# First-group expert weight loading, issue order of the first group's matmuls, and small router bookkeeping

A Trainium2 kernel in Tile, reviewed for correctness before it was run.

## The reference

~~~python
import math
import jax, jax.numpy as jnp
from jax import lax
import numpy as np
D_MODEL = 1024
BATCH = 1
SEQ = 256
DEPTH = 1
D_MIX = D_MODEL
D_MLSTM = D_MIX // 2
D_DIFF = D_MIX - D_MLSTM
ML_HEADS = 4
ML_HD = D_MLSTM // ML_HEADS
CONV_W = 4
CHUNK = 128
DA_HEADS = 4
DA_VD = D_DIFF // DA_HEADS
DA_QD = DA_VD // 2
Q_BLOCK = 128
REL_BUCKETS = 32
REL_MAX_DIST = 128
N_GROUPS = 4
EXP_PER_GROUP = 8
N_EXPERTS = N_GROUPS * EXP_PER_GROUP
TOP_K_FINE = 2
D_FF_EXP = 512
EPS = 1e-6
SUBLN_EPS = 1e-5
IN_COLS = 3 * D_MLSTM + 3 * D_DIFF
kernel_name = 'hybrid_mlstm_diffattn_hmoe'
def rmsnorm(x, g, eps=EPS):
    xf = x.astype(jnp.float32)
    y = xf * lax.rsqrt(jnp.mean(xf * xf, axis=-1, keepdims=True) + eps)
    return (y * g.astype(jnp.float32)).astype(x.dtype)
def head_layernorm(h, g):
    mu = jnp.mean(h, axis=-1, keepdims=True)
    var = jnp.mean(jnp.square(h - mu), axis=-1, keepdims=True)
    return (h - mu) * lax.rsqrt(var + EPS) * g.astype(jnp.float32)
def causal_conv(x, w, b):
    c = x.shape[-1]
    y = lax.conv_general_dilated(x, w[:, None, :].astype(x.dtype), window_strides=(1,),
                                 padding=[(CONV_W - 1, 0)],
                                 dimension_numbers=('NWC', 'WIO', 'NWC'),
                                 feature_group_count=c)
    return y + b.astype(x.dtype)
def mlstm_chunkwise(q, k, v, i_pre, logf):
    bsz, s, nh, d = q.shape
    nc = s // CHUNK
    def chunks(t):
        return t.reshape(bsz, nc, CHUNK, nh, d).transpose(1, 0, 3, 2, 4)
    def gchunks(t):
        return t.reshape(bsz, nc, CHUNK, nh).transpose(1, 0, 3, 2)
    tril = jnp.tril(jnp.ones((CHUNK, CHUNK), dtype=bool))
    def step(carry, xs):
        cmat, nvec, m = carry
        qc, kc, vc, ic, fc = xs
        b = jnp.cumsum(fc, axis=-1)
        inter = b + m[..., None]
        dmat = jnp.where(tril, b[..., :, None] - b[..., None, :] + ic[..., None, :], -jnp.inf)
        m_t = jnp.maximum(inter, jnp.max(dmat, axis=-1))
        w = jnp.exp(dmat - m_t[..., None]) * jnp.einsum('bhtd,bhsd->bhts', qc, kc)
        sp = jnp.exp(inter - m_t)
        num = sp[..., None] * jnp.einsum('bhtk,bhvk->bhtv', qc, cmat) + jnp.einsum('bhts,bhsv->bhtv', w, vc)
        den = sp * jnp.einsum('bhtk,bhk->bht', qc, nvec) + jnp.sum(w, axis=-1)
        h = num / jnp.maximum(jnp.abs(den), jnp.exp(-m_t))[..., None]
        b_end = b[..., -1]
        g = b_end[..., None] - b + ic
        m_new = jnp.maximum(b_end + m, jnp.max(g, axis=-1))
        wk = jnp.exp(g - m_new[..., None])
        decay = jnp.exp(b_end + m - m_new)
        c_new = decay[..., None, None] * cmat + jnp.einsum('bhs,bhsv,bhsk->bhvk', wk, vc, kc)
        n_new = decay[..., None] * nvec + jnp.einsum('bhs,bhsk->bhk', wk, kc)
        return (c_new, n_new, m_new), h
    init = (jnp.zeros((bsz, nh, d, d), jnp.float32), jnp.zeros((bsz, nh, d), jnp.float32),
            jnp.zeros((bsz, nh), jnp.float32))
    _, hs = lax.scan(step, init, (chunks(q), chunks(k), chunks(v), gchunks(i_pre), gchunks(logf)))
    return hs.transpose(1, 0, 3, 2, 4).reshape(bsz, s, nh, d)
def mlstm_group(c, v, z, conv_w, conv_b, w_mq, w_mk, w_mgate, b_mgate, m_norm_g, m_skip):
    bsz, s, _ = c.shape
    c_act = jax.nn.silu(causal_conv(c, conv_w, conv_b))
    ch = c_act.reshape(bsz, s, ML_HEADS, ML_HD)
    q = jnp.einsum('bshd,hde->bshe', ch, w_mq)
    k = jnp.einsum('bshd,hde->bshe', ch, w_mk)
    vh = v.reshape(bsz, s, ML_HEADS, ML_HD)
    gin = jnp.concatenate([q.reshape(bsz, s, -1), k.reshape(bsz, s, -1), v], axis=-1)
    gates = (gin @ w_mgate).astype(jnp.float32) + b_mgate.astype(jnp.float32)
    i_pre = gates[..., :ML_HEADS]
    logf = jax.nn.log_sigmoid(gates[..., ML_HEADS:])
    h = mlstm_chunkwise(q.astype(jnp.float32), (k * (ML_HD ** -0.5)).astype(jnp.float32),
                        vh.astype(jnp.float32), i_pre, logf)
    h = head_layernorm(h, m_norm_g.reshape(ML_HEADS, ML_HD)).reshape(bsz, s, D_MLSTM)
    h = h + m_skip.astype(jnp.float32) * c_act.astype(jnp.float32)
    o = jax.nn.sigmoid(z.astype(jnp.float32))
    return (o * h).astype(c.dtype)
def rel_bucket(qpos, kpos):
    n = jnp.maximum(qpos[:, None] - kpos[None, :], 0)
    max_exact = REL_BUCKETS // 2
    large = max_exact + (jnp.log(jnp.maximum(n, 1).astype(jnp.float32) / max_exact)
                         / math.log(REL_MAX_DIST / max_exact) * (REL_BUCKETS - max_exact)).astype(jnp.int32)
    large = jnp.minimum(large, REL_BUCKETS - 1)
    return jnp.where(n < max_exact, n, large)
def diff_attention(q, k, v, lam, rel_bias):
    bsz, s = q.shape[0], q.shape[1]
    nb = s // Q_BLOCK
    scale = DA_QD ** -0.5
    qb = jnp.moveaxis(q.reshape(bsz, nb, Q_BLOCK, DA_HEADS, 2, DA_QD), 1, 0)
    kpos = jnp.arange(s)
    def block(args):
        q_blk, bi = args
        qpos = bi * Q_BLOCK + jnp.arange(Q_BLOCK)
        bias = rel_bias[rel_bucket(qpos, kpos)].transpose(2, 0, 1).astype(jnp.float32)
        mask = kpos[None, :] <= qpos[:, None]
        logits = jnp.einsum('bqhcd,bkhcd->bchqk', q_blk, k).astype(jnp.float32) * scale + bias[None, None]
        p = jax.nn.softmax(jnp.where(mask, logits, -jnp.inf), axis=-1)
        a = p[:, 0] - lam * p[:, 1]
        return jnp.einsum('bhqk,bkhd->bqhd', a.astype(v.dtype), v)
    out = lax.map(block, (qb, jnp.arange(nb)))
    return jnp.moveaxis(out, 0, 1).reshape(bsz, s, DA_HEADS, DA_VD)
def hier_moe(h, w_rg, b_rg, w_re, b_re, w_eg, w_eu, w_ed):
    bsz, s, d = h.shape
    t = h.reshape(-1, d)
    lg = (t @ w_rg).astype(jnp.float32) + b_rg.astype(jnp.float32)
    pg = jax.nn.softmax(lg, axis=-1)
    _, g_idx = lax.top_k(lg, 1)
    pg_sel = jnp.take_along_axis(pg, g_idx, axis=-1)
    le = jnp.einsum('nd,dge->nge', t, w_re).astype(jnp.float32) + b_re.astype(jnp.float32)
    le_sel = jnp.take_along_axis(le, g_idx[:, :, None], axis=1)[:, 0]
    top_v, top_i = lax.top_k(le_sel, TOP_K_FINE)
    pw = jax.nn.softmax(top_v, axis=-1)
    eid = g_idx * EXP_PER_GROUP + top_i
    gates = jnp.sum(jax.nn.one_hot(eid, N_EXPERTS, dtype=jnp.float32) * (pg_sel * pw)[..., None], axis=1)
    gates = gates.astype(t.dtype)
    out = jnp.zeros_like(t)
    for e in range(N_EXPERTS):
        hid = jax.nn.silu(t @ w_eg[e]) * (t @ w_eu[e])
        out = out + gates[:, e:e + 1] * (hid @ w_ed[e])
    return out.reshape(bsz, s, d)
def setup_inputs(seed: int = 0) -> dict:
    key = jax.random.key(seed)
    ks = jax.random.split(key, 32)
    f32 = jnp.float32
    def nrm(k, shape, sc):
        return jax.random.normal(k, shape, f32) * sc
    L = DEPTH
    b_i = nrm(ks[7], (L, ML_HEADS), 0.1)
    b_f = jnp.linspace(3.0, 6.0, ML_HEADS, dtype=f32)[None, :] + nrm(ks[8], (L, ML_HEADS), 0.01)
    return {
        'x': nrm(ks[0], (BATCH, SEQ, D_MODEL), 1.0),
        'w_in': nrm(ks[1], (L, D_MODEL, IN_COLS), D_MODEL ** -0.5),
        'conv_w': nrm(ks[2], (L, CONV_W, D_MLSTM), CONV_W ** -0.5),
        'conv_b': nrm(ks[3], (L, D_MLSTM), 0.01),
        'w_mq': nrm(ks[4], (L, ML_HEADS, ML_HD, ML_HD), ML_HD ** -0.5),
        'w_mk': nrm(ks[5], (L, ML_HEADS, ML_HD, ML_HD), ML_HD ** -0.5),
        'w_mgate': nrm(ks[6], (L, 3 * D_MLSTM, 2 * ML_HEADS), 0.1 * (3 * D_MLSTM) ** -0.5),
        'b_mgate': jnp.concatenate([b_i, b_f], axis=-1),
        'm_norm_g': 1.0 + nrm(ks[9], (L, D_MLSTM), 0.02),
        'm_skip': 1.0 + nrm(ks[10], (L, D_MLSTM), 0.02),
        'lambda_qk': nrm(ks[11], (L, 4, DA_QD), 0.1),
        'da_norm_g': 1.0 + nrm(ks[12], (L, DA_VD), 0.02),
        'rel_bias': nrm(ks[13], (REL_BUCKETS, DA_HEADS), 0.2),
        'w_out': nrm(ks[14], (L, D_MIX, D_MODEL), D_MIX ** -0.5),
        'norm1_g': 1.0 + nrm(ks[15], (L, D_MODEL), 0.02),
        'norm2_g': 1.0 + nrm(ks[16], (L, D_MODEL), 0.02),
        'w_rg': nrm(ks[17], (L, D_MODEL, N_GROUPS), D_MODEL ** -0.5),
        'b_rg': nrm(ks[18], (L, N_GROUPS), 0.01),
        'w_re': nrm(ks[19], (L, D_MODEL, N_GROUPS, EXP_PER_GROUP), D_MODEL ** -0.5),
        'b_re': nrm(ks[20], (L, N_GROUPS, EXP_PER_GROUP), 0.01),
        'w_eg': nrm(ks[21], (L, N_EXPERTS, D_MODEL, D_FF_EXP), D_MODEL ** -0.5),
        'w_eu': nrm(ks[22], (L, N_EXPERTS, D_MODEL, D_FF_EXP), D_MODEL ** -0.5),
        'w_ed': nrm(ks[23], (L, N_EXPERTS, D_FF_EXP, D_MODEL), D_FF_EXP ** -0.5),
        'normf_g': 1.0 + nrm(ks[24], (D_MODEL,), 0.02),
    }
def reference(x, w_in, conv_w, conv_b, w_mq, w_mk, w_mgate, b_mgate, m_norm_g, m_skip,
              lambda_qk, da_norm_g, rel_bias, w_out, norm1_g, norm2_g, w_rg, b_rg, w_re, b_re,
              w_eg, w_eu, w_ed, normf_g):
    bsz, s, _ = x.shape
    splits = [D_MLSTM, 2 * D_MLSTM, 3 * D_MLSTM, 3 * D_MLSTM + D_DIFF, 3 * D_MLSTM + 2 * D_DIFF]
    for l in range(DEPTH):
        lam_init = 0.8 - 0.6 * math.exp(-0.3 * l)
        h = rmsnorm(x, norm1_g[l])
        proj = h @ w_in[l]
        c, vm, z, qd, kd, vd = jnp.split(proj, splits, axis=-1)
        y_m = mlstm_group(c, vm, z, conv_w[l], conv_b[l], w_mq[l], w_mk[l], w_mgate[l], b_mgate[l],
                          m_norm_g[l], m_skip[l])
        lq = lambda_qk[l].astype(jnp.float32)
        lam = jnp.exp(jnp.dot(lq[0], lq[1])) - jnp.exp(jnp.dot(lq[2], lq[3])) + lam_init
        y_d = diff_attention(qd.reshape(bsz, s, DA_HEADS, 2, DA_QD), kd.reshape(bsz, s, DA_HEADS, 2, DA_QD),
                             vd.reshape(bsz, s, DA_HEADS, DA_VD), lam, rel_bias)
        y_d = (rmsnorm(y_d, da_norm_g[l], SUBLN_EPS) * (1.0 - lam_init)).reshape(bsz, s, D_DIFF)
        x = x + jnp.concatenate([y_m, y_d.astype(x.dtype)], axis=-1) @ w_out[l]
        h2 = rmsnorm(x, norm2_g[l])
        x = x + hier_moe(h2, w_rg[l], b_rg[l], w_re[l], b_re[l], w_eg[l], w_eu[l], w_ed[l])
    return rmsnorm(x, normf_g)
_drawn_inputs = setup_inputs
def setup_inputs(seed=0):
    import zlib
    import numpy as np
    out = dict(_drawn_inputs(seed))
    spreads = {}
    factors = {'conv_b': 3.477,
     'm_norm_g': 13.716,
     'm_skip': 27.27,
     'da_norm_g': 11.427,
     'b_rg': 15.374,
     'b_re': 20.548,
     'normf_g': 8.111,
     'norm2_g': 5.242}
    for name, (base, spread) in spreads.items():
        noise = np.random.default_rng([zlib.crc32(name.encode()), seed]).standard_normal(out[name].shape)
        drawn = base * np.exp(spread * noise) if base else spread * noise
        out[name] = __import__('jax').numpy.asarray(drawn.astype(out[name].dtype))
    for name, factor in factors.items():
        out[name] = (out[name] * factor).astype(out[name].dtype)
    return out
~~~

## The kernel before

This version passed the check below.

Parts that the change does not touch are left out, as marked.

~~~python
import math
from contextlib import ExitStack, nullcontext
import numpy as np
import concourse.bass as bass
import concourse.tile as tile
from concourse import mybir
from concourse._compat import with_exitstack
F32 = mybir.dt.float32
BF16 = mybir.dt.bfloat16
F32R = mybir.dt.float32r
I32 = mybir.dt.int32
U32 = mybir.dt.uint32
AF = mybir.ActivationFunctionType
OP = mybir.AluOpType
AX = mybir.AxisListType
P = 128
S = 256
NT = 2
D = 1024
KD = 8
H = 4
NE = 32
NR = 40
NG = 4
EPG = 8
FF = 512
CAP = 64
NEG = -1.0e30
BIG = 1.0e4
EPS = 1e-6
SUB_EPS = 1e-5
LAM_INIT = 0.2
SET_EXP_LN = "natural_log_exp_and_others"
NWA, NWB, NWZ = 6, 11, 6
NPJ = 4
NST = 4
NWARM, NW1, NW2, NW3, NW5 = 9, 2, 10, 4, (8, 4, 4, 3)
NL = 3
A_ID, A_COL, A_N = 0, 128, 128 + 53
R_CW, R_CB, R_MN, R_MS, R_DA, R_N1, R_N2, R_NF = 0, 16, 20, 24, 28, 29, 37, 45
B_IO, B_N2, B_CAP, B_KM, B_KC, B_KEEP = 0, 64, 72, 104, 136, 176
B_TRI, B_ONE, B_IG, B_WR, B_RB, B_N = 176, 304, 432, 464, 784, 824
N_FIX, N_PAIRED = 4, 12
M_WQ, M_WK, M_WG, M_SEL, M_BG, M_BKT, M_REL, M_LAM, M_MASK, M_N = 0, 512, 1024, 1408, 1444, 1445, 1829, 1833, 2089, 2345
# ... lines 45 to 92 left out
def kernel_body(ctx: ExitStack, tc: tile.TileContext,
                       x, w_in, w_out, w_eg, w_eu, w_ed, pack_a, pack_b, pack_m, out, dbg=None):
    nc = tc.nc
    V, A, G, T, SY = nc.vector, nc.scalar, nc.gpsimd, nc.tensor, nc.sync
    PS = bass.MemoryType.PSUM
    def dap(t, off, ap):
        return bass.AP(tensor=t.tensor, offset=t.offset + off, ap=ap)
    cp = ctx.enter_context(tc.tile_pool(name="cp", bufs=1, side="left"))
    wa = ctx.enter_context(tc.tile_pool(name="wa", bufs=NWA, side="left"))
    dr = ctx.enter_context(tc.tile_pool(name="dr", bufs=1, space=bass.MemoryType.DRAM))
    bx = ExitStack()
    p1, p2, p3, p4 = (bx.enter_context(tc.tile_pool(name=f"p{i}", bufs=1, side="left")) for i in range(1, 5))
    bj, bz = ExitStack(), ExitStack()
    psj = bj.enter_context(tc.tile_pool(name="psj", bufs=1, space=PS, side="left"))
    px = bz.enter_context(tc.tile_pool(name="px", bufs=1, side="right"))
    pc = bz.enter_context(tc.tile_pool(name="pc", bufs=1, side="right"))
    pz = bz.enter_context(tc.tile_pool(name="pz", bufs=1, side="right"))
    py = bz.enter_context(tc.tile_pool(name="py", bufs=1, side="right"))
    ps = bz.enter_context(tc.tile_pool(name="ps", bufs=1, space=PS, side="right"))
    A.preload_act_table_set(SET_EXP_LN)
    warm = cp.tile([P, P], BF16, name="warm")
    V.memset(warm, 1.0)
    ca = cp.tile([P, A_N], F32, name="ca")
    cb = cp.tile([P, B_KEEP], F32, name="cb")
    R1 = py.tile([P, S], F32, name="R1")
    cr = py.tile([P, B_N - B_KEEP], F32, name="cr")
    cm = p1.tile([P, M_MASK], F32, name="cm")
    mask = p2.tile([P, S], F32, name="mask")
    xs = p4.tile([P, NT, D], F32, name="xs")
# ... lines 122 to 127 left out
    def pj():
        return psj.tile([P, 512], F32, name="pj", tag="pj", bufs=NPJ)
    def pm():
        return ps.tile([P, 512], F32, name="pm", tag="pm", bufs=8 - NPJ)
    def t4(shape, dt=F32, name="t4"):
        return p1.tile(shape, dt, name=name, tag="t4", bufs=2)
    behind = [None, None]
    def rstd_of(ss, n, scale, eps, tag="rs"):
        v, r, y = (cp.tile([P, n], F32, name=tag + c, tag=tag + c, bufs=2 if tag == "rs" else 1) for c in "vry")
        o = cp.tile([P, n], F32, name=tag + "o", tag=tag + "o", bufs=6 if tag == "rs" else 1)
# ... lines 138 to 151 left out
    def w_half():
        return wa.tile([P, 4, 512], F32, name="w", tag="w")
    def keep_warm(n, pw, after=None):
        wide = warm[:, None, :].to_broadcast([P, 4, P])
        for _ in range(n):
# ... lines 157 to 162 left out
    NIN = 3 * D
# ... lines 164 to 184 left out
    hH = p3.tile([P, KD, S], F32R, name="hH")
    hL = p3.tile([P, KD, S], F32R, name="hL")
    ss1 = p4.tile([P, NT], F32, name="ss1")
    def two(k):
        return [(pz, px)[k % 2].tile([P, 512], F32R, name=n, tag=n, bufs=NST // 2) for n in ("wh", "wl")]
    def split(raw, to):
        wh, wl = to
        with tc.high_priority():
            A.activation(wh, raw, AF.Copy)
            V.tensor_tensor(wl, raw, wh.bitcast(F32), op=OP.subtract)
# ... lines 195 to 206 left out
    def proj_T(c0, behind={}):
        o = [pj() for _ in range(2)]
        for k2 in range(4):
            if c0 == 0:
                x_T(k2)
            for k in (2 * k2, 2 * k2 + 1):
                wh, wl = split(blocks[c0][k // 4][:, k % 4], two(k))
                with tc.issue_after(behind[k].ins) if k in behind else nullcontext():
                    for m in range(4):
                        om = o[m // 2][:, (m % 2) * S:(m % 2 + 1) * S]
# ... lines 217 to 219 left out
                        T.matmul(om, wh[:, cs], hL[:, k], start=False, stop=False, skip_group_check=True)
                        T.matmul(om, wl[:, cs], hH[:, k], start=False, stop=(k == KD - 1), skip_group_check=True)
        return [o[m // 2][:, (m % 2) * S:(m % 2 + 1) * S] for m in range(4)]
    def proj_tok(c0):
        o = [pj() for _ in range(NT)]
        for k in range(KD):
            wh, wl = split(blocks[c0][k // 4][:, k % 4], two(k))
            for t in range(NT):
                ts = slice(t * P, (t + 1) * P)
                T.matmul(o[t], hH[:, k, ts], wh, start=(k == 0), stop=False)
                T.matmul(o[t], hL[:, k, ts], wh, start=False, stop=False)
                T.matmul(o[t], hH[:, k, ts], wl, start=False, stop=(k == KD - 1))
        return o
    cpad = t4([P, H, S + 3], name="cpad")
    V.memset(cpad[:, :, 0:3], 0.0)
    cT = pc.tile([P, H, S], F32, name="cT")
# ... lines 236 to 241 left out
    with tc.high_priority():
        pt = pm()
        T.matmul(pt[:H, :384], cm[:33, M_REL:M_REL + H], cm[:33, M_BKT:M_BKT + 384], start=True, stop=True)
        brow = p1.tile([H, 384], F32, name="brow")
        V.tensor_copy(brow, pt[:H, :384])
        bdr = dr.tile([H, P, 384], F32, name="bdr")
        SY.dma_start(bdr, brow[:, None, :].to_broadcast([H, P, 384]))
        bt = p2.tile([P, H, S], F32, name="bt")
        SY.dma_start(bt, bass.AP(tensor=bdr.tensor, offset=bdr.offset + 127, ap=[[383, P], [P * 384, H], [1, S]]))
    for h in range(H):
        V.tensor_tensor(cpad[:, h, 3:], o[h], R1, op=OP.mult)
# ... lines 253 to 264 left out
    ld = p4.tile([P, 2], F32, name="ld")
    lp = p1.tile([P, 2, 64], F32, name="lp")
# ... lines 267 to 269 left out
    nlam = p4.tile([P, 1], F32, name="nlam")
    V.tensor_tensor(nlam, ld[:, 1:2], ld[:, 0:1], op=OP.subtract)
    V.tensor_scalar(nlam, nlam, -LAM_INIT, None, op0=OP.add)
    va = p2.tile([P, NT, H, P + 1], F32, name="va")
# ... lines 274 to 278 left out
    qk = p2.tile([P, H, 2, S], F32, name="qk")
    qT, kT = qk[:, :, 0], qk[:, :, 1]
    for h in range(H):
        pq = pm()
        T.matmul(pq[:, :S], cm[:, M_WQ + h * P:M_WQ + (h + 1) * P], cT[:, h], start=True, stop=True)
        T.matmul(pq[:, S:], cm[:, M_WK + h * P:M_WK + (h + 1) * P], cT[:, h], start=True, stop=True)
        (V.tensor_copy if h % 2 else A.copy)(qk[:, h], pq.rearrange("p (i s) -> p i s", i=2))
    vT = t4([P, H, S], name="vT")
    for h2 in range(2):
# ... lines 288 to 292 left out
    pg = pm()
    for n, src in enumerate((vT, qT, kT)):
        for j in range(4):
            c = (8, 0, 4)[n] + j
            T.matmul(pg[32 * j:32 * (j + 1), :S], cm[:, M_WG + 32 * c:M_WG + 32 * (c + 1)], src[:, j],
                     start=(n == 0), stop=(n == 2))
    gp = p1.tile([P, S], F32, name="gp")
# ... lines 300 to 302 left out
    def gt(name):
        return p1.tile([4, S], F32, name=name)
    gi, gf, ga, bb, mm = (gt(n) for n in ("gi", "gf", "ga", "bb", "mm"))
    lf, ones_r = ga, one[:4, 0:1].to_broadcast([4, S])
    nm = p1.tile([4, S], F32, name="nm")
    nmH, nmL = (p2.tile([4, S], F32R, name=n) for n in ("nmH", "nmL"))
    id4 = p2.tile([4, 4], F32R, name="id4")
# ... lines 310 to 316 left out
    aa = p1.tile([4, 2, S], F32, name="aa")
# ... lines 318 to 328 left out
    ac = p4.tile([P, 2, NT, H], F32, name="ac")
    V.tensor_copy(ac, pt[:, :16].rearrange("p (i t h) -> p i t h", i=2, t=NT))
    enm = p4.tile([P, NT, H], F32, name="enm")
    A.activation(enm, ac[:, 1], AF.Exp, scale=-1.0)
    qdT = p2.tile([P, H, S], F32, name="qdT")
    kdT = p2.tile([P, H, S], F32, name="kdT")
# ... lines 335 to 340 left out
    for h in range(H):
        V.tensor_tensor(kdT[:, h], o[h], R1, op=OP.mult)
    Es, pe = [], None
    for h in range(H):
        pM = pm()
        for n in (nmH, nmL):
            with nullcontext() if pe is None else tc.issue_after(pe.ins):
                pe = T.matmul(pM[:, :S], id4[:, h:h + 1].to_broadcast([4, P]), n, start=(n is nmH), stop=(n is nmL))
        E = p2.tile([P, S + P], F32, name="E", tag="E", bufs=H)
        V.scalar_tensor_tensor(E[:, :S], pM[:, :S], ac[:, 0, 0, h:h + 1], mask, op0=OP.add, op1=OP.add)
# ... lines 351 to 353 left out
    vd = p3.tile([P, NT, 512], F32, name="vd")
    o = proj_tok(2560)
    wo = []
    for j in range(2):
        for kk in (1, 0):
            w = w_half()
            SY.dma_start(w, dap(w_out, kk * 4 * P * D + j * 512, [[D, P], [P * D, 4], [1, 512]]))
            wo.append(w)
    for t in range(NT):
        A.activation(vd[:, t], o[t], AF.Copy, scale=r1[:, t:t + 1])
    hn = py.tile([P, NT, H, P + 1], F32, name="hn", tag="hn")
    st6 = p4.tile([P, H, NT, 6], F32, name="st6")
    mv = p4.tile([P, H, NT, 2], F32, name="mv")
    r_h = p4.tile([P, H, NT], F32, name="r_h")
    v_h = p4.tile([P, H, NT], F32, name="v_h")
    yH = pz.tile([P, KD, S], F32R, name="yH")
    yL = pz.tile([P, KD, S], F32R, name="yL")
    tq = (slice(0, P), slice(P, P + S))
    mx = p4.tile([P, H, 2, NT], F32, name="mx")
    sm_ = p4.tile([P, H, 2, NT], F32, name="sm_")
    sr = p4.tile([P, H, 2, NT], F32, name="sr")
    ls = []
    for h in range(H):
        l = p4.tile([P, 2, S + P], F32, name="l", tag="l", bufs=H)
# ... lines 378 to 399 left out
    sd = p4.tile([P, H, NT], F32, name="sd")
    pos, po_ends = [], []
    for h in range(H):
# ... lines 403 to 415 left out
        for t in range(NT):
            A.activation(p4.tile([P, P], F32, name="sq2", tag="sq2", bufs=2), po[:, t * P:(t + 1) * P], AF.Square,
# ... lines 418 to 423 left out
    for h in range(H):
        W = Es[h]
        pv = pj()[:, :NT * (P + 1)].rearrange("p (t d) -> p t d", t=NT)
        T.matmul(pv[:, 0], W[:, :P], va[:, 0, h], start=True, stop=True)
        T.matmul(pv[:, 1], W[:, P:S], va[:, 0, h], start=True, stop=False)
        T.matmul(pv[:, 1], W[:, S:], va[:, 1, h], start=False, stop=True)
        (V.tensor_copy if h % 2 else A.copy)(hn[:, :, h], pv)
        for t in range(NT):
            V.bn_stats(st6[:, h, t], hn[:, t, h, :P])
# ... lines 433 to 482 left out
    zs = pc.tile([P, H, S], F32, name="zs")
# ... lines 484 to 490 left out
    for h in range(H):
        tm = py.tile([P, S], F32, name="tm", tag="tm", bufs=2)
# ... lines 493 to 496 left out
    pacc = ctx.enter_context(tc.tile_pool(name="pacc", bufs=1, space=PS, side="left", reuse_waits="tile"))
    acc = [[pacc.tile([P, 512], F32, name=f"acc{j}{t}") for t in range(NT)] for j in range(2)]
# ... lines 499 to 502 left out
    wbs = [ctx.enter_context(tc.tile_pool(name=f"wb{i}", bufs=1, side="left", reuse_waits="tile"))
           for i in range(NWB)]
    xc = ctx.enter_context(tc.tile_pool(name="xc", bufs=1, side="left", reuse_waits="tile"))
    ss2 = py.tile([P, NT, 4], F32, name="ss2")
    trib = py.tile([P, P], BF16, name="trib")
    V.tensor_copy(trib, cr[:, B_TRI - B_KEEP:B_ONE - B_KEEP])
    px1 = bz.enter_context(tc.tile_pool(name="px1", bufs=1, side="right", reuse_waits="tile"))
    x1c = xc.tile([P, NT, KD, P], F32, name="x1c")
    wr = cr[:, B_WR - B_KEEP:B_RB - B_KEEP].rearrange("p (k n) -> p k n", k=KD)
    wrg = py.tile([P, KD, NR], F32, name="wrg")
    V.tensor_tensor(wrg, wr, ca[:, A_COL + R_N2:A_COL + R_N2 + KD, None].to_broadcast([P, KD, NR]), op=OP.mult)
    pl, pw = pm(), pm()
    def keep_x1(j, after):
        with tc.issue_after(after.ins):
            for t in range(NT):
                A.copy(x1c[:, t, :, j * 64:(j + 1) * 64],
                       acc[j][t].rearrange("p (q k) -> p k q", k=KD))
    cols = ((0, 512), (512, 256), (768, 256))
    for b, (c0, nc_) in enumerate(cols):
# ... lines 522 to 524 left out
        if b == 1:
            rooms = [[v[:, i:i + 256] for v in room] for room in (two(0), two(0)) for i in (0, 256)]
        for n, k in enumerate((4, 5, 6, 7, 0, 1, 2, 3) if b else (4, 5, 0, 1, 2, 3, 6, 7)):
            wh, wl = split(wo[2 * j + 1 - k // 4][:, k % 4, cs], rooms[n % 4] if b else two(n))
            for t in range(NT):
                ts = slice(t * P, (t + 1) * P)
                T.matmul(po[t], yH[:, k, ts], wh, start=False, stop=False, skip_group_check=True)
                T.matmul(po[t], yL[:, k, ts], wh, start=False, stop=False, skip_group_check=True)
                T.matmul(po[t], yH[:, k, ts], wl, start=False, stop=(n == KD - 1), skip_group_check=True)
        for i in range(c0 // 256, (c0 + nc_) // 256):
            last = i == 3
            po = [acc[j][t][:, i % 2 * 256:(i % 2 + 1) * 256] for t in range(NT)]
            x1 = px1.tile([P, NT, 256], F32, name="x1", tag="x1", bufs=2)
            for t in range(NT):
                (A.copy if t else V.tensor_copy)(x1[:, t], po[t])
            for t in range(NT):
                sq = py.tile([P, 256], BF16, name="tm", tag="tm", bufs=2)
                if last and t == 0:
                    V.tensor_tensor_reduce(out=sq, in0=x1[:, t], in1=x1[:, t], scale=1.0, scalar=0.0, op0=OP.mult,
                                           op1=OP.add, accum_out=ss2[:, t, i:i + 1])
                else:
                    A.activation(sq, x1[:, t], AF.Square, accum_out=ss2[:, t, i:i + 1])
            if i == 0:
                xT2 = py.tile([P, 2, 2, S], F32, name="x1T", tag="hn")
            x1T = xT2[:, i % 2]
            for m in range(2):
                if m == 0 or b:
                    pt = pm()
                    first = m
                for t in range(NT):
                    c = (m - first) * S + t * P
                    pe = T.transpose(pt[:, c:c + P], x1[:, t, m * P:(m + 1) * P], ident)
                if m == 1 or b:
                    ev = (A.copy if m else V.tensor_copy)(x1T[:, first:m + 1].rearrange("p j s -> p (j s)"),
                                                          pt[:, :(m + 1 - first) * S])
            if last:
                keep_warm(NW1, pw, pe)
            for t in range(NT):
                for m in range(2):
                    pe = T.matmul(pl[:, (2 * i + t) * NR:(2 * i + t + 1) * NR], x1T[:, m, t * P:(t + 1) * P],
                                  wrg[:, 2 * i + m], start=(m == 0), stop=(m == 1))
            pv = pl[:, 2 * i * NR:2 * (i + 1) * NR].rearrange("p (t n) -> p t n", t=NT)
            if i == 0:
                lg = py.tile([P, NT, NR], F32, name="lg")
                V.tensor_copy(lg, pv)
            elif not last:
                V.tensor_tensor(lg, lg, pv, op=OP.add)
            if i == 1:
                keep_x1(0, ev)
    keep_warm(NW2, pw, pe)
    if dbg is not None:
        for j in range(2):
            for t in range(NT):
                SY.dma_start(dap(dbg, t * P * D + j * 512, [[D, P], [1, 512]]), x1[j][:, t])
    def sm(name, n, dt=F32, pool=py):
        return pool.tile([P, NT, n], dt, name=name)
    s2 = sm("s2", 1)
    V.tensor_reduce(s2, ss2, axis=AX.X, op=OP.add)
    r2 = rstd_of(s2.rearrange("p t o -> p (t o)"), NT, 1.0 / D, EPS)
    keep_x1(1, behind[0])
    for t in range(NT):
        V.scalar_tensor_tensor(lg[:, t], lg[:, t], r2[:, t:t + 1], cr[:, B_RB - B_KEEP:], op0=OP.mult, op1=OP.add)
    for t in range(NT):
        V.scalar_tensor_tensor(lg[:, t], pv[:, t], r2[:, t:t + 1], lg[:, t], op0=OP.mult, op1=OP.add)
    def top8(name, v):
        v8, i8 = sm(name + "v", 8), sm(name + "i", 8, U32)
        for t in range(NT):
            V.max(out=v8[:, t], in_=v[:, t])
        for t in range(NT):
            V.max_index(out=i8[:, t], in_max=v8[:, t], in_values=v[:, t])
        return v8, i8
    lgg = lg[:, :, :NG]
    vg, ig = top8("g", lg[:, :, :8])
    gm = vg[:, :, 0:1]
    le = sm("le", NE)
    V.tensor_tensor(le, cr[:, None, B_IG - B_KEEP:B_WR - B_KEEP].to_broadcast([P, NT, NE]), ig[:, :, 0:1].to_broadcast([P, NT, NE]),
                    op=OP.not_equal)
    V.scalar_tensor_tensor(le, le, NEG, lg[:, :, 8:], op0=OP.mult, op1=OP.add)
    v8, i8 = top8("e", le)
    oh2 = py.tile([P, NT, 2, NE], BF16, name="oh2")
    V.tensor_tensor(oh2, iota[:, None, None, :NE].to_broadcast([P, NT, 2, NE]),
                    i8[:, :, 0:2, None].to_broadcast([P, NT, 2, NE]), op=OP.is_equal)
    oh = sm("oh", NE, BF16, cp)
    pr_ = pm()
    for i in range(2):
        T.matmul(pr_[:, :NE], trib, oh2[:, 0, i], start=(i == 0), stop=(i == 1))
    for i in range(2):
        T.matmul(pr_[:, NE:2 * NE], warm, oh2[:, 0, i], start=(i == 0), stop=False)
    for i in range(2):
        pe = T.matmul(pr_[:, NE:2 * NE], trib, oh2[:, 1, i], start=False, stop=(i == 1))
    keep_warm(NW3, pw, pe)
    V.tensor_tensor(oh, oh2[:, :, 0], oh2[:, :, 1], op=OP.add)
    rk = sm("rk", NE)
    V.tensor_scalar(rk, oh, -BIG, BIG, op0=OP.mult, op1=OP.add)
    V.tensor_tensor(rk, rk, pr_[:, :2 * NE].rearrange("p (t e) -> p t e", t=NT), op=OP.add)
    eg, pgs, ew, w12, wt = sm("eg", NG), sm("pgs", 1), sm("ew", 1), sm("w12", 2), sm("wt", NE)
    V.tensor_tensor(eg, lgg, gm.to_broadcast([P, NT, NG]), op=OP.subtract)
    A.activation(eg, eg, AF.Exp)
    V.tensor_reduce(pgs, eg, axis=AX.X, op=OP.add)
    V.tensor_tensor(ew, v8[:, :, 1:2], v8[:, :, 0:1], op=OP.subtract)
    A.activation(ew, ew, AF.Exp)
    V.scalar_tensor_tensor(w12[:, :, 0:1], ew, 1.0, pgs, op0=OP.add, op1=OP.mult)
    V.reciprocal(w12[:, :, 0:1], w12[:, :, 0:1])
    V.tensor_tensor(w12[:, :, 1:2], w12[:, :, 0:1], ew, op=OP.mult)
    w2 = py.tile([P, NT, 2, NE], F32, name="w2")
    G.tensor_tensor(w2, oh2, w12[:, :, :, None].to_broadcast([P, NT, 2, NE]), op=OP.mult)
    G.tensor_tensor(wt, w2[:, :, 0], w2[:, :, 1], op=OP.add)
    X = cp.tile([P, NT, 2, NE], F32, name="X")
    rw = cp.tile([P, NT, N_FIX + 1], F32, name="rw")
    V.tensor_copy(X[:, :, 0], rk)
    for t in range(NT):
        A.copy(rw[:, t, 0:1], r2[:, t:t + 1])
        G.tensor_scalar(X[:, t, 1], wt[:, t], r2[:, t:t + 1], None, op0=OP.mult)
        G.tensor_copy(rw[:, t, 1:], X[:, t, 1, :N_FIX])
    bz.close()
    wzs = [ctx.enter_context(tc.tile_pool(name=f"wz{i}", bufs=1, side="right", reuse_waits="tile"))
           for i in range(NWZ - 1)]
    mp = ctx.enter_context(tc.tile_pool(name="mp", bufs=1, side="right", reuse_waits="tile"))
    psm = ctx.enter_context(tc.tile_pool(name="psm", bufs=4, space=PS, side="right", reuse_waits="tile"))
    def pmm():
        return psm.tile([P, 512], F32, name="pmm", tag="pmm", bufs=4)
    pgu = po2 = pmm
    wzs.append(ctx.enter_context(tc.tile_pool(name="wzl", bufs=1, side="right", reuse_waits="tile")))
    order = [wa] + wbs[:7] + [wa] + wbs[7:9] + [wa] + wbs[9:] + [wa] + wzs[:2] + [wa] * 2 + wzs[2:]
    count, loaded = [0], [None]
    pairs = [range(j, j + 2) for j in range(N_FIX, N_PAIRED, 2)]
    fours = [range(j, j + 4) for j in range(N_PAIRED, NE, 4)]
    groups = [range(N_FIX)]
    for i, js in enumerate(fours):
        groups += pairs[i:i + 1] + [js]
    LAST = len(groups) - 1
    assert sum(map(len, groups)) == NE and len(groups[LAST]) == 4
    def slot():
        w = order[count[0] % len(order)].tile([P, 4, 512], F32, name="w", tag="w")
        count[0] += 1
        return w.rearrange("p a b -> p (a b)")
    def load_w(src, rows, hf):
        w = [slot() for _ in rows]
        for i, v in enumerate(w):
            o = hf * 2048
            if isinstance(rows[i], int):
                r = dap(src, rows[i] * D * FF + o, [[4096, P], [1, 2048]])
            else:
                if isinstance(rows[i], bass.AP):
                    rows[i] = SY.value_load(rows[i], min_val=0, max_val=NE - 1)
                r = of_expert(src, rows[i])[:, o:o + 2048]
            loaded[0] = SY.dma_start(v, r)
        return w
    def load_by_columns(src, rows):
        w = [[slot() for _ in rows] for _ in range(2)]
        for hf, k0, k1, j in ((0, 0, 2, 0), (1, 0, 2, 0), (0, 0, 2, 1), (1, 0, 1, 1), (1, 1, 2, 1)):
            for v, e in zip(w[hf], rows):
                at = [a.rearrange("p (k c) -> p k c", k=2)[:, k0:k1, j * 512:(j + 1) * 512]
                      for a in (v, of_expert(src, e)[:, hf * 2048:(hf + 1) * 2048])]
                with tc.issue_after(loaded[0].ins):
                    loaded[0] = SY.dma_start(*at)
        return w
    def of_expert(src, e):
        return src.rearrange("o e d f -> (o e) (d f)")[bass.ds(e, 1)].rearrange("e (p n) -> (e p) n", p=P)
    def slots(n, G_, rw_):
        m = rw_.shape[2]
        pt = pmm()
        for t in range(NT):
            T.transpose(pt[:n, t * P:(t + 1) * P], G_[:, t], ident)
        for t in range(NT):
            T.matmul(pt[:n, S:S + m], G_[:, t], rw_[:, t], start=(t == 0), stop=(t == NT - 1))
        S_ = mp.tile([P, S], F32R, name="S_", tag="S_", bufs=2)
        rg = mp.tile([P, 2], F32, name="rg", tag="rg", bufs=2)
        V.tensor_copy(S_[:n], pt[:n, :S])
        V.tensor_copy(rg[:n], pt[:n, S:S + 2])
        for i in range(1, m - 1):
            c = slice(i * P // (m - 1), (i + 1) * P // (m - 1))
            V.tensor_copy(rg[c, 1:2], pt[c, S + 1 + i:S + 2 + i])
        return S_, rg[:, 1:2], rg[:, 0:1]
    def gather(n, G_, xg=None, per=4, ks=range(KD)):
        if xg is None:
            xg = mp.tile([P, KD, P], F32, name="xg", tag="xg", bufs=1)
        for k0 in ks[::per]:
            px_ = pmm()
            for i in range(per):
                for t in range(NT):
                    T.matmul(px_[:, i * P:i * P + n], x1c[:, t, k0 + i], G_[:, t], start=(t == 0), stop=(t == NT - 1))
            V.tensor_tensor(xg[:, k0:k0 + per, :n], px_.rearrange("p (k s) -> p k s", k=4)[:, :per, :n],
                            cb[:, B_N2 + k0:B_N2 + k0 + per, None].to_broadcast([P, per, n]), op=OP.mult)
        return xg
    def free(i):
        w = order[(count[0] + i) % len(order)].tile([P, 4, 512], F32, name="w", tag="w")
        return w.rearrange("p a b -> p (a b)")
    def hidden(n, sg_, pu_, gs, to=None):
        hid = mp.tile([P, 512], F32R, name="oH", tag="oH", bufs=1).bitcast(F32).rearrange("p (k s) -> p k s", k=4)
# ... lines 715 to 719 left out
        hT = mp.tile([P, 512], F32R, name="oL", tag="oL", bufs=1).bitcast(F32) if to is None else to
# ... lines 721 to 723 left out
    def halves(n, oj):
        oH = mp.tile([P, 512], F32R, name="oH", tag="oH", bufs=1)
        oL = mp.tile([P, 512], F32R, name="oL", tag="oL", bufs=1)
# ... lines 727 to 733 left out
    def one_hot(js):
        n, cap = len(js), P // len(js)
        r = (X if js[0] < N_FIX else Xs)[:, :, 0, js[0]:js[0] + n, None]
        Gm = mp.tile([P, NT, n, cap], F32, name="Gm", tag="Gm", bufs=1)
        V.tensor_tensor(Gm, iota[:, None, None, :cap].to_broadcast([P, NT, n, cap]),
                        r.to_broadcast([P, NT, n, cap]), op=OP.is_equal)
        return Gm
    def prep(g):
        js = groups[g]
        Gm = one_hot(js).rearrange("p t e c -> p t (e c)")
        if js[0] < N_FIX:
            r = rw
        elif js[0] < N_PAIRED:
            r = rw2[:, :, (js[0] - N_FIX) // 2]
        else:
            r = rw4[:, :, (js[0] - N_PAIRED) // 4]
        return gather(P, Gm), *slots(P, Gm, r)
    def load(g):
        ws = {}
        src = {"g": w_eg, "u": w_eu, "d": w_ed}
        js = groups[g]
        rows = list(js) if js[0] < N_FIX else [permi[0:1, j:j + 1] for j in js]
        for n_, hf in [(n_, hf) for hf in range(2) for n_ in "gu"] + [("d", 0), ("d", 1)] if g == 0 else \
                [(n_, hf) for n_ in "gud" for hf in range(2)]:
            if g < LAST or n_ != "d":
                for i, w in enumerate(load_w(src[n_], rows, hf)):
                    ws[n_, i, hf] = w
        if g == LAST:
            for hf, w_ in enumerate(load_by_columns(w_ed, rows)):
                for i, w in enumerate(w_):
                    ws["d", i, hf] = w
        return ws
    up_end, down_end = [None], [None]
    def up(ws, n_, xg, p_=None, ks=range(KD)):
        if p_ is None:
            p_ = pgu()
        n = len(ws) // 6
        cap = P // n
        for k in ks:
            for i in range(n):
                k4 = k % 4
                up_end[0] = T.matmul(p_[i * cap:(i + 1) * cap], xg[:, k, i * cap:(i + 1) * cap],
                         ws[n_, i, k // 4][:, k4 * FF:(k4 + 1) * FF], start=(k == 0), stop=(k == KD - 1))
        return p_
    def gate(ws, xg, rs, sg_=None, p_=None):
        if sg_ is None:
            sg_ = mp.tile([P, FF], F32R, name="oL", tag="oL", bufs=1).bitcast(F32)
        A.activation(sg_, up(ws, "g", xg) if p_ is None else p_, AF.Silu, scale=rs[:, :1])
        return sg_
    def down(ws, hT, ojs, ks=range(4), js=range(2)):
        n = len(ws) // 6
        cap = P // n
        for k in ks:
            for j in js:
                for i in range(n):
                    c0 = (k % 2) * D + j * 512
                    down_end[0] = T.matmul(ojs[j][i * cap:(i + 1) * cap], hT[:, k, i * cap:(i + 1) * cap],
                             ws["d", i, k // 2][:, c0:c0 + 512], start=(k == 0), stop=(k == 3))
        return ojs
    Xs = mp.tile([P, NT, 2, NE], F32, name="Xs")
    rw2 = mp.tile([P, NT, (N_PAIRED - N_FIX) // 2, 3], F32, name="rw2")
    rw4 = mp.tile([P, NT, (NE - N_PAIRED) // 4, 5], F32, name="rw4")
    permf = mp.tile([P, NE], F32, name="permf")
    permi = mp.tile([P, NE], I32, name="permi")
    ext = mp.tile([P, NE], F32, name="ext")
    beg = mp.tile([P, NE], F32, name="beg")
    nov = mp.tile([P, 1], I32, name="nov")
    ctr = mp.tile([P, 1], F32, name="ctr")
    cnt = mp.tile([NE, 1], F32, name="cnt")
    Pm = mp.tile([2 * NE, 2 * NE], F32, name="Pm")
    def by_load():
# ... lines 805 to 813 left out
        room = mp.tile([P, 512], F32R, name="oH", tag="oH", bufs=1).bitcast(F32)[:E2]
# ... lines 815 to 824 left out
        V.tensor_scalar(Pe, Pm[:NE, :NE], ec[:NE], None, op0=OP.mult)
        pe = T.matmul(pc[:, 3 * NE:4 * NE], warm[:NE], Pe, start=True, stop=True)
        V.tensor_copy(permi, pc[:, 3 * NE:4 * NE])
        V.tensor_copy(permf, pc[:, 3 * NE:4 * NE])
        yield pe
    def in_order():
        E2 = 2 * NE
        XT = mp.tile([P, 512], F32R, name="oH", tag="oH", bufs=1).bitcast(F32)[:E2, :S]
# ... lines 833 to 835 left out
        V.tensor_copy(XT, pt[:E2, :S])
        px_ = pmm()
        for t in range(NT):
            T.matmul(px_[:, t * E2:(t + 1) * E2], XT[:, t * P:(t + 1) * P], Pm, start=True, stop=True)
        V.tensor_copy(Xs, px_[:, :NT * E2].rearrange("p (t a e) -> p t a e", t=NT, a=2))
        for t in range(NT):
            A.copy(rw2[:, t, :, 0], r2[:, t:t + 1].to_broadcast([P, (N_PAIRED - N_FIX) // 2]))
            A.copy(rw4[:, t, :, 0], r2[:, t:t + 1].to_broadcast([P, (NE - N_PAIRED) // 4]))
        V.tensor_copy(rw2[:, :, :, 1:], Xs[:, :, 1, N_FIX:N_PAIRED].rearrange("p t (a e) -> p t a e", e=2))
        V.tensor_copy(rw4[:, :, :, 1:], Xs[:, :, 1, N_PAIRED:].rearrange("p t (a e) -> p t a e", e=4))
        T.matmul(px_[:, 2 * E2:2 * E2 + NE], cnt.to_broadcast([NE, P]), Pm[:NE, :NE], start=True, stop=True)
        more = mp.tile([P, NT, 2, CAP], F32, name="Gm", tag="Gm", bufs=1)
        tmp, over = more[:, 0, 0, :NE], more[:, 0, 1, :NE]
        V.tensor_tensor(over, px_[:, 2 * E2:2 * E2 + NE], cb[:, B_CAP:B_CAP + NE], op=OP.subtract)
        V.tensor_scalar(ext, over, float(CAP), None, op0=OP.is_gt)
        for j in range(2, S // CAP + 1):
# ... lines 852 to 856 left out
        V.memset(ctr, 0.0)
    ws = load(0)
    with tc.high_priority():
        Gm = one_hot(groups[0]).rearrange("p t e c -> p t (e c)")
    positions = by_load()
    next(positions)
    xg = gather(P, Gm, None, 2, range(2))
    pe = next(positions)
    with tc.issue_after(pe.ins):
        gather(P, Gm, xg, 2, range(2, 4))
    p_0 = {"g": up(ws, "g", xg, None, range(1))}
    with tc.issue_after(up_end[0].ins):
        pe = next(positions)
    with tc.issue_after(pe.ins):
        up(ws, "g", xg, p_0["g"], range(1, 4))
    p_0["u"] = up(ws, "u", xg, None, range(4))
    with tc.issue_after(up_end[0].ins):
        gather(P, Gm, xg, 2, range(4, KD))
    in_order()
    for n_ in "gu":
        up(ws, n_, xg, p_0[n_], range(4, KD))
    pre = xg, *slots(P, Gm, rw)
    for pr in range(LAST):
        xg, S_, gs, rs = pre
        sg_ = gate(ws, xg, rs, None, None if pr else p_0["g"])
        pu_ = up(ws, "u", xg) if pr else p_0["u"]
        pre = prep(pr + 1)
        hT = hidden(P, sg_, pu_, gs)
        ws_n = load(pr + 1)
        for j, oj in enumerate(down(ws, hT, [po2(), po2()])):
            scatter(P, S_, oj, j)
        ws = ws_n
    xg_l, S_l, gs_l, rs_l = pre
    room = free(0)
    sg_l = gate(ws, xg_l, rs_l, room[:, :FF])
    wx_free = [free(i) for i in range(1, 7)]
    pu_l = up(ws, "u", xg_l)
    nfb, zt, jk, hT_l = (free(i) for i in range(7, 11))
    hT_l = hidden(P, sg_l, pu_l, gs_l, hT_l[:, :512])
# ... lines 896 to 902 left out
    with tc.If(n_ov > 0):
        with tc.For_i(0, n_ov, 1):
            tm = mp.tile([P, NT, 2, CAP], F32, name="Gm", tag="Gm", bufs=1)
# ... lines 906 to 910 left out
            jj = mp.tile([P, 3], F32, name="jj")
            ei = mp.tile([P, 1], I32, name="ei")
# ... lines 913 to 920 left out
            cr = mp.tile([P, NT, 1], F32, name="cr")
            cw = mp.tile([P, NT, 2], F32, name="cw")
# ... lines 923 to 927 left out
            V.tensor_reduce(cw[:, :, 1:2], bx_, axis=AX.X, op=OP.add)
            V.tensor_copy(cw[:, :, 0:1], r2[:, :, None])
            eid = SY.value_load(ei[0:1, 0:1], min_val=0, max_val=NE - 1)
            wx = {}
            for n_, src in (("g", w_eg), ("u", w_eu), ("d", w_ed)):
                v = of_expert(src, eid)
                for hf in range(2):
                    wx[n_, hf] = wx_free[len(wx)]
                    SY.dma_start(wx[n_, hf], v[:, hf * 2048:(hf + 1) * 2048])
            Gm = mp.tile([P, NT, 2, CAP], F32, name="Gm", tag="Gm", bufs=1)[:, :, 0]
            V.tensor_tensor(Gm, iota[:, None, :].to_broadcast([P, NT, CAP]), cr.to_broadcast([P, NT, CAP]), op=OP.is_equal)
            xg = gather(CAP, Gm, room[:, FF:FF + KD * P].rearrange("p (k s) -> p k s", k=KD))
            S_, gs, rs = slots(CAP, Gm, cw)
            pg_, pu_ = pgu(), pgu()
            for n_, p_ in (("g", pg_), ("u", pu_)):
                for k in range(KD):
                    k4 = k % 4
                    T.matmul(p_[:CAP], xg[:, k, :CAP], wx[n_, k // 4][:, k4 * FF:(k4 + 1) * FF],
                             start=(k == 0), stop=(k == KD - 1))
            sg_ = mp.tile([P, 512], F32R, name="oL", tag="oL", bufs=1).bitcast(F32)
            nr = mp.tile([P, 1], F32, name="nr")
# ... lines 949 to 960 left out
    ss = mp.tile([P, NT, 2], F32, name="ss")
# ... lines 962 to 966 left out
    def square(j, t):
        sq = mp.tile([P, KD, P], F32, name="xg", tag="xg", bufs=1).rearrange("p k s -> p (k s)")[:, :FF]
# ... lines 969 to 975 left out
    def scale(t, i, E, rf):
        z = zt[t][:, i * 512:(i + 1) * 512]
        if E is A:
            A.activation(z, z, AF.Copy, scale=rf)
        elif i and t:
            V.scalar_tensor_tensor(z, acc[i][t], rf, nfb[:, i * 512:(i + 1) * 512], op0=OP.mult, op1=OP.mult)
        else:
            V.tensor_scalar(z, z, rf, None, op0=OP.mult)
        (A if E is A else SY).dma_start(dap(out, t * P * D + i * 512, [[D, P], [1, 512]]), z)
    last_end = [up_end[0]]
    def last_down(j, pieces):
        end = None
        for ks, n in pieces:
            with tc.issue_after((end or last_end[0]).ins):
                down(ws, hT_l, oj, ks, (j,))
                end = down_end[0]
            if n:
# ... lines 993 to 1006 left out
    rf = rms(0)
    with tc.issue_after(behind[1].ins):
        gain(1, 0)
    square(1, 1)
# ... lines 1011 to 1015 left out
_BIG = ["x", "w_in", "w_out", "w_eg", "w_eu", "w_ed"]
_OUTS = [((1, 256, 1024), 'float32')]
# ... lines 1018 to 1020 left out
def kernel(**inputs):
# ... lines 1022 to 1025 left out
    for name, a in laid_out(inputs).items():
        arrays[f"in_{name}_dram"] = a
        args.append(nc.dram_tensor(f"in_{name}_dram", a.shape, mybir.dt.from_np(a.dtype), kind="ExternalInput").ap())
    for i, (shape, dtype) in enumerate(_OUTS):
        args.append(nc.dram_tensor(f"out_{i}_dram", shape, mybir.dt.from_np(np.dtype(dtype)),
                                   kind="ExternalOutput").ap())
    with tile.TileContext(nc, schedule_with_timeline_sim=True) as tc:
        kernel_body(tc, *args)
    r = _run(nc, [arrays], core_ids=[0])
    return r.results[0]["out_0_dram"]
~~~

## The change

The first expert group's gate and up weights now arrive as one tile per contraction chunk `k`, holding all four fixed experts, so the first matmuls can start after two loads instead of waiting for whole half-experts. Gathers, the sort that finds expert positions, and the gate and up matmuls are chained on the tensor engine in the order their operands arrive. The router also drops a few vector instructions: the last logit part is added before scaling, and the slot ranks are written straight into `X`.

~~~diff
--- before.py
+++ after.py
@@ -566,9 +566,9 @@
             pv = pl[:, 2 * i * NR:2 * (i + 1) * NR].rearrange("p (t n) -> p t n", t=NT)
             if i == 0:
                 lg = py.tile([P, NT, NR], F32, name="lg")
                 V.tensor_copy(lg, pv)
-            elif not last:
+            else:
                 V.tensor_tensor(lg, lg, pv, op=OP.add)
             if i == 1:
                 keep_x1(0, ev)
     keep_warm(NW2, pw, pe)
@@ -583,10 +583,8 @@
     r2 = rstd_of(s2.rearrange("p t o -> p (t o)"), NT, 1.0 / D, EPS)
     keep_x1(1, behind[0])
     for t in range(NT):
         V.scalar_tensor_tensor(lg[:, t], lg[:, t], r2[:, t:t + 1], cr[:, B_RB - B_KEEP:], op0=OP.mult, op1=OP.add)
-    for t in range(NT):
-        V.scalar_tensor_tensor(lg[:, t], pv[:, t], r2[:, t:t + 1], lg[:, t], op0=OP.mult, op1=OP.add)
     def top8(name, v):
         v8, i8 = sm(name + "v", 8), sm(name + "i", 8, U32)
         for t in range(NT):
             V.max(out=v8[:, t], in_=v[:, t])
@@ -615,9 +613,10 @@
     keep_warm(NW3, pw, pe)
     V.tensor_tensor(oh, oh2[:, :, 0], oh2[:, :, 1], op=OP.add)
     rk = sm("rk", NE)
     V.tensor_scalar(rk, oh, -BIG, BIG, op0=OP.mult, op1=OP.add)
-    V.tensor_tensor(rk, rk, pr_[:, :2 * NE].rearrange("p (t e) -> p t e", t=NT), op=OP.add)
+    X = cp.tile([P, NT, 2, NE], F32, name="X")
+    V.tensor_tensor(X[:, :, 0], rk, pr_[:, :2 * NE].rearrange("p (t e) -> p t e", t=NT), op=OP.add)
     eg, pgs, ew, w12, wt = sm("eg", NG), sm("pgs", 1), sm("ew", 1), sm("w12", 2), sm("wt", NE)
     V.tensor_tensor(eg, lgg, gm.to_broadcast([P, NT, NG]), op=OP.subtract)
     A.activation(eg, eg, AF.Exp)
     V.tensor_reduce(pgs, eg, axis=AX.X, op=OP.add)
@@ -628,11 +627,9 @@
     V.tensor_tensor(w12[:, :, 1:2], w12[:, :, 0:1], ew, op=OP.mult)
     w2 = py.tile([P, NT, 2, NE], F32, name="w2")
     G.tensor_tensor(w2, oh2, w12[:, :, :, None].to_broadcast([P, NT, 2, NE]), op=OP.mult)
     G.tensor_tensor(wt, w2[:, :, 0], w2[:, :, 1], op=OP.add)
-    X = cp.tile([P, NT, 2, NE], F32, name="X")
     rw = cp.tile([P, NT, N_FIX + 1], F32, name="rw")
-    V.tensor_copy(X[:, :, 0], rk)
     for t in range(NT):
         A.copy(rw[:, t, 0:1], r2[:, t:t + 1])
         G.tensor_scalar(X[:, t, 1], wt[:, t], r2[:, t:t + 1], None, op0=OP.mult)
         G.tensor_copy(rw[:, t, 1:], X[:, t, 1, :N_FIX])
@@ -695,16 +692,17 @@
         for i in range(1, m - 1):
             c = slice(i * P // (m - 1), (i + 1) * P // (m - 1))
             V.tensor_copy(rg[c, 1:2], pt[c, S + 1 + i:S + 2 + i])
         return S_, rg[:, 1:2], rg[:, 0:1]
+    gat_end = [None]
     def gather(n, G_, xg=None, per=4, ks=range(KD)):
         if xg is None:
             xg = mp.tile([P, KD, P], F32, name="xg", tag="xg", bufs=1)
         for k0 in ks[::per]:
             px_ = pmm()
             for i in range(per):
                 for t in range(NT):
-                    T.matmul(px_[:, i * P:i * P + n], x1c[:, t, k0 + i], G_[:, t], start=(t == 0), stop=(t == NT - 1))
+                    gat_end[0] = T.matmul(px_[:, i * P:i * P + n], x1c[:, t, k0 + i], G_[:, t], start=(t == 0), stop=(t == NT - 1))
             V.tensor_tensor(xg[:, k0:k0 + per, :n], px_.rearrange("p (k s) -> p k s", k=4)[:, :per, :n],
                             cb[:, B_N2 + k0:B_N2 + k0 + per, None].to_broadcast([P, per, n]), op=OP.mult)
         return xg
     def free(i):
@@ -747,15 +745,23 @@
             r = rw2[:, :, (js[0] - N_FIX) // 2]
         else:
             r = rw4[:, :, (js[0] - N_PAIRED) // 4]
         return gather(P, Gm), *slots(P, Gm, r)
+    def of(ws, n_, i, k):
+        if ("k", n_, k) in ws:
+            return ws["k", n_, k][:, i * FF:(i + 1) * FF]
+        return ws[n_, i, k // 4][:, (k % 4) * FF:(k % 4 + 1) * FF]
     def load(g):
-        ws = {}
+        ws = {"n": len(groups[g])}
         src = {"g": w_eg, "u": w_eu, "d": w_ed}
         js = groups[g]
         rows = list(js) if js[0] < N_FIX else [permi[0:1, j:j + 1] for j in js]
-        for n_, hf in [(n_, hf) for hf in range(2) for n_ in "gu"] + [("d", 0), ("d", 1)] if g == 0 else \
-                [(n_, hf) for n_ in "gud" for hf in range(2)]:
+        for k in range(KD) if g == 0 else ():
+            for n_ in "gu":
+                ws["k", n_, k] = slot()
+                SY.dma_start(ws["k", n_, k].rearrange("p (e f) -> p e f", e=N_FIX),
+                             dap(src[n_], k * FF, [[4096, P], [D * FF, N_FIX], [1, FF]]))
+        for n_, hf in [(n_, hf) for n_ in ("gud" if g else "d") for hf in range(2)]:
             if g < LAST or n_ != "d":
                 for i, w in enumerate(load_w(src[n_], rows, hf)):
                     ws[n_, i, hf] = w
         if g == LAST:
@@ -766,23 +772,22 @@
     up_end, down_end = [None], [None]
     def up(ws, n_, xg, p_=None, ks=range(KD)):
         if p_ is None:
             p_ = pgu()
-        n = len(ws) // 6
+        n = ws["n"]
         cap = P // n
         for k in ks:
             for i in range(n):
-                k4 = k % 4
                 up_end[0] = T.matmul(p_[i * cap:(i + 1) * cap], xg[:, k, i * cap:(i + 1) * cap],
-                         ws[n_, i, k // 4][:, k4 * FF:(k4 + 1) * FF], start=(k == 0), stop=(k == KD - 1))
+                         of(ws, n_, i, k), start=(k == 0), stop=(k == KD - 1))
         return p_
     def gate(ws, xg, rs, sg_=None, p_=None):
         if sg_ is None:
             sg_ = mp.tile([P, FF], F32R, name="oL", tag="oL", bufs=1).bitcast(F32)
         A.activation(sg_, up(ws, "g", xg) if p_ is None else p_, AF.Silu, scale=rs[:, :1])
         return sg_
     def down(ws, hT, ojs, ks=range(4), js=range(2)):
-        n = len(ws) // 6
+        n = ws["n"]
         cap = P // n
         for k in ks:
             for j in js:
                 for i in range(n):
@@ -860,22 +865,29 @@
         Gm = one_hot(groups[0]).rearrange("p t e c -> p t (e c)")
     positions = by_load()
     next(positions)
     xg = gather(P, Gm, None, 2, range(2))
-    pe = next(positions)
+    with tc.issue_after(gat_end[0].ins):
+        pe = next(positions)
     with tc.issue_after(pe.ins):
         gather(P, Gm, xg, 2, range(2, 4))
-    p_0 = {"g": up(ws, "g", xg, None, range(1))}
-    with tc.issue_after(up_end[0].ins):
+    with tc.issue_after(gat_end[0].ins):
         pe = next(positions)
+    p_0 = {"g": None, "u": None}
+    def first(k, after):
+        for n_ in "gu":
+            with tc.issue_after(after.ins):
+                p_0[n_] = up(ws, n_, xg, p_0[n_], (k,))
+            after = up_end[0]
+        return after
+    for k in range(4):
+        pe = first(k, pe)
     with tc.issue_after(pe.ins):
-        up(ws, "g", xg, p_0["g"], range(1, 4))
-    p_0["u"] = up(ws, "u", xg, None, range(4))
-    with tc.issue_after(up_end[0].ins):
         gather(P, Gm, xg, 2, range(4, KD))
+    pe = gat_end[0]
+    for k in range(4, KD):
+        pe = first(k, pe)
     in_order()
-    for n_ in "gu":
-        up(ws, n_, xg, p_0[n_], range(4, KD))
     pre = xg, *slots(P, Gm, rw)
     for pr in range(LAST):
         xg, S_, gs, rs = pre
         sg_ = gate(ws, xg, rs, None, None if pr else p_0["g"])
~~~

## The check

The check is the build for the chip, then a run in the instruction-level simulator with its race detector on. The run must end, and the outputs must be finite and agree with the reference within bounds. The ways it can end:

A. it passes
B. a data race: two accesses to the same memory (SBUF, PSUM or DRAM) that nothing orders, a PSUM bank conflict among them
C. a semaphore race: a wait that different increments can meet, or an increment or clear that is not ordered with a wait and can change what the wait sees
D. deadlock or hang: instructions wait on each other for ever, whether the build finds the cycle, the simulator stops, or the run times out
E. NaN or inf turns up in an output or on the way
F. wrong values: finite, but they differ from the reference by more than the check allows
G. a read of memory that was never written or still holds another tile's data, or an access out of bounds
H. the build refuses the kernel: no space, an operand or instruction that the hardware rules do not allow, or a check of the builder such as low-precision accumulation
I. the chip stops the program with an error

## The review, before the run

**Weight layout of group 0.** The old path read `ws[n_, i, k // 4][:, k4 * FF:(k4 + 1) * FF]` from a half loaded at `rows[i] * D * FF + hf * 2048` with partition step 4096. Chunk `k` of expert `e` therefore sits at `e*D*FF + p*4096 + k*512`.

The new DMA `dap(src[n_], k * FF, [[4096, P], [D * FF, N_FIX], [1, FF]])` reads exactly that address. It lands at column `e*512`, and `of` reads `[:, i * FF:(i + 1) * FF]`. Source and destination are both 128 x 4 x 512, and `groups[0]` is experts 0 to 3. Safe.

**Dictionary size.** `ws` now has an extra key and differently shaped entries, so `len(ws) // 6` would be wrong. Both visible users, `up` and `down`, now take `ws["n"]`, which is 4, 2 or 4. For later groups no `("k", ...)` key exists, so `of` falls back to the old slice.

**Slot ring.** `order` has 6 `wa`, 11 `wbs` and 6 `wzs` entries, 23 in all. Group 0 still takes 16 + 8 = 24 slots, so later indices and `free(i)` are unchanged.
- The sixteen gate and up chunks use indices 0 to 15, all distinct.
- Index 23 wraps to `wa` and waits for the tile of index 0. That is now `("k","g",0)`, freed after the first gate matmuls, earlier than before.
- Those matmuls need `Gm`, `x1c` and DMA 0, and nothing behind DMA 23 on the sync queue. No cycle.

**PSUM slots (`pmm`, 4).** The visible first-write order after the position tile `pc` is two gather tiles, `p_0["g"]`, `p_0["u"]`, two more gather tiles, `pt` and `px_` of `in_order`, then `pt` of `slots`.
- `pc` is read last by the `permi` and `permf` copies, which now precede both accumulators.
- The tight spot is `in_order`. Its `px_` stays live until `over` is written into `more`. `more` shares tag `Gm` (bufs=1) and waits for `slots(P, Gm, rw)`.
- Live then: both accumulators, `px_` and the `pt` of `slots`, exactly 4. Those `slots` matmuls need nothing from `more`. The earlier version had the same four.

**Issue edges.** The chain is gather 0–1, position stage two, gather 2–3, stage three, chunks 0–3 with gate before up, gather 4–7, chunks 4–7. Each edge points to an instruction already traced on the tensor engine. No gather consumes position results, so the added edges close no loop. The generator is still advanced three times, and stages two and three already returned an instruction.

**Accumulation.** `first` passes `p_0[n_]` back into `up`. `start=(k == 0)` therefore fires once per 32-partition quadrant and `stop` at `k == 7`. Gate and up interleave in different banks. The Trainium skill's PSUM page ties the clearing to bank and quadrant, so neither disturbs the other.

**Reads of `xg`.** Chunks 0–3 follow the two gathers that write them, and chunks 4–7 follow `range(4, KD)`. Tile adds the data waits.

**Router logits.** With `else:`, parts 1, 2 and 3 are all added, then one scale and bias follows: `(a + b)*r2 + c` in place of `a*r2 + c + b*r2`. The algebra is the same, differing only in the last fp32 bits. Only a nearly tied expert choice could flip, which is unlikely over 256 tokens. The removed second loop was the only shown use of `pv` after the logit loop. Each add has one PSUM input.

**`X`.** It is still a `cp` tile and is written before any visible reader. VectorE writes plane 0 and GpSimd writes plane 1. The slot ranks are written straight into plane 0, so no later code depends on the removed copy.

**Names.** `first` was an integer in the earlier transpose loop, which has finished by then. `of` and `gat_end` are new.

**Least trust.** The `pmm` and `Gm` balance around `in_order` deserves the least trust, because parts of `by_load` and `in_order` are not shown. The count still fits and the pressure is no higher than before.

Chances: A 92%, B 1%, C 0.5%, D 3%, E 0.5%, F 1.5%, G 0.5%, H 0.8%, I 0.2%.

Forecast: A

## The result

The version passed the check. It also gave the right result on a Trainium2 chip.

## Why

**Weight chunks of group 0.** Each new tile must hold the values that `of` later reads.
- Expert `e`, partition `p`, chunk `k` begins at `e*D*FF + p*4096 + k*512`. The DMA `dap(src[n_], k * FF, [[4096, P], [D * FF, N_FIX], [1, FF]])` walks that address, and expert `i` lands at column `i*512`.
- `of` returns `[:, i * FF:(i + 1) * FF]` for these tiles and the old slice otherwise.
- An offset of `k * P * FF`, as if the contraction rows were blocked by 128, would pair other rows with `xg[:, k]`. The result would be finite and wrong (not run).

**Slot ring.** `order` has 23 entries and group 0 takes 8·2 + 8 = 24 tiles. Counting from 0, tile 0 is the `k = 0` gate chunk and tile 23 is the last down half.
- Tile 23 is the seventh tile from `wa`, after 0, 8, 11, 14, 17 and 18, and `NWA` is 6. It therefore needs a release in that pool.
- In code order the holder's DMA comes first, then the DMA of tile 23, then the gate matmuls that release tile 0.
- Those matmuls need DMA 0, `Gm` and `x1c`, and through `tc.issue_after` the gathers of chunks 0–3 and the position stages. No printed line makes any of these wait for tile 23.

**Tensor-engine order.** Every `issue_after` in the changed chain names an instruction already traced: `gat_end[0]`, `pe` or `up_end[0]`. `gather(P, Gm, xg, 2, range(4, KD))` is traced before `first(4, ...)`, so the read of `xg[:, 4]` depends on its write. With `first(4)` ahead of that gather, the matmul would read columns not yet written (not run).

**Accumulators.** `first` stores the result of `up` in `p_0[n_]` and passes it back.
- `start=(k == 0)` opens each group once and `stop` comes at `k == 7`.
- If `None` were passed at every `k`, later chunks would go to fresh tiles without a start (not run).
- Gate and up alternate, but each is a full 2 KiB tile. The four experts write partitions `i*32:(i+1)*32`. The Trainium skill's PSUM page puts the clearing effect of a start at bank and quadrant, so no start clears another group's bits.

**PSUM and `Gm`.** `more` reuses the single `Gm` slot, so it waits for `slots(P, Gm, rw)`, which comes later in the code. Meanwhile `px_` of `in_order` stays held.
- The live tiles are two accumulators, `px_` and the `pt` of `slots`: four of four.
- The `slots` matmuls need nothing from `more`, so the wait ends.
- The version before had the same four and passed.

**Router.** The `else:` adds the last part to `lg`, and the separate `pv[:, t] * r2` loop is gone. Both edits are needed. With only the first, the last 256 columns would count twice. With only the second, they would be missing. `(a + b)*r2 + c` replaces `a*r2 + c + b*r2`, a change of rounding only.

**`X`.** The tile's creation moves up with its first write. VectorE fills plane 0 straight from `rk` and `pr_`, and GpSimd fills plane 1.

**Not settled.** Most of `by_load` and part of `in_order` are not printed, so their own PSUM tiles cannot be counted from the text. That they fit rests on the passing run. One passing run also does not show how close any routing choice came to a tie.

## On a chip

A simulator pass leaves open whether a near-tied router choice falls the same way in the chip's arithmetic; as for the PSUM flags that earlier kernels leave behind, the Trainium skill's PSUM page says those flags persist. The printed `start=(k == 0)` opens each of these groups with a clear, and the chip run reported here gave the right result, so in that run neither did harm that the comparison could see.

## The review in hindsight

The forecast was right. The deciding steps were matching the DMA address to `of`, finding that tile 23's slot is released by early gate matmuls that do not wait for it, and counting four `pmm` tiles around `in_order`.

One statement is false: "`len(ws) // 6` would be wrong". Group 0 has 1 + 16 + 8 = 25 entries, a pair has 13 and a later group of four has 25. Integer division by 6 gives 4, 2 and 4, the right sizes. The explicit `ws["n"]` is clearer, but the old expression would have survived by luck of rounding. The count was asserted there, not worked out.

The list "need `Gm`, `x1c` and DMA 0" is also incomplete. `pe = first(k, pe)` places those matmuls behind the position stages through issue edges, so these belong in the search for a cycle. The printed parts of those stages wait on no weight load, so the conclusion stands.

## What to carry to other kernels

When a load is cut along another axis, write out the source address and the landing column for one general element and compare both with the slice the reader takes. Then recount the slot ring: find the first tile that wraps, the release it needs, and every data and issue edge in front of that release. When a sum is moved to another place, check that each part is added exactly once across both edits. Evaluate a suspicious size expression with real numbers before calling it wrong.
